# A change to a kernel

A Trainium2 kernel in raw Bass. Each change is traced through the code before it is run; then its result is given, and at the end why.

## The inputs

From the reference program:

~~~python
D_MODEL = 1024
BATCH = 1
SEQ = 256
DEPTH = 2
DEC_BATCH = 8
DEC_SEQ = 1
PAST_LEN = 2048
PAGE_SIZE = 128
PLE_DIM = 256
EPS = 1e-6
ROPE_BASE = 10000.0
CONV_DIM = 512
CONV_WIDTH = 31
CONV_STATE = CONV_WIDTH - 1
RET_HEADS = 4
RET_DK = 128
RET_DV = 256
RET_CHUNK = 128
MLA_HEADS = 8
MLA_Q_LORA = 384
MLA_KV_LORA = 256
MLA_NOPE = 64
MLA_ROPE = 32
MLA_V = 64
MLA_QK = MLA_NOPE + MLA_ROPE
MLA_QBLOCK = 128
D_FF = -(-8 * D_MODEL // (3 * 256)) * 256
IN_SIZES = (2 * CONV_DIM, RET_HEADS * RET_DK, RET_HEADS * RET_DK, RET_HEADS * RET_DV, RET_HEADS * RET_DV,
            MLA_Q_LORA, MLA_KV_LORA, MLA_ROPE, 3 * D_MODEL)
IN_DIM = sum(IN_SIZES)
kernel_name = 'hybrid_conv_retention_mla_decoder_step'
~~~

The reference program's inputs, by name, type and shape:

~~~text
x_prompt: float32 [1, 256, 1024]
x_sample: float32 [8, 1, 1024]
p_prompt: float32 [2, 1, 256, 256]
p_sample: float32 [2, 8, 1, 256]
cache_ckv: float32 [2, 160, 128, 256]
cache_kpe: float32 [2, 160, 128, 32]
state_ret: float32 [2, 8, 4, 128, 256]
state_conv: float32 [2, 8, 30, 512]
page_table: int32 [8, 16]
g_mix: float32 [2, 1024]
w_in: float32 [2, 1024, 7840]
w_dw: float32 [2, 31, 512]
b_dw: float32 [2, 512]
g_cln: float32 [2, 512]
b_cln: float32 [2, 512]
w_conv_out: float32 [2, 512, 1024]
g_rgn: float32 [2, 1024]
w_ret_out: float32 [2, 1024, 1024]
g_qa: float32 [2, 384]
w_uq: float32 [2, 384, 768]
g_qn: float32 [2, 96]
g_kva: float32 [2, 256]
w_uk: float32 [2, 256, 512]
w_uv: float32 [2, 256, 512]
g_kn: float32 [2, 96]
w_mla_out: float32 [2, 512, 1024]
w_out: float32 [2, 1024, 1024]
g_ffn: float32 [2, 1024]
w_gate: float32 [2, 1024, 2816]
w_up: float32 [2, 1024, 2816]
w_down: float32 [2, 2816, 1024]
g_ple: float32 [2, 1024]
w_ple_gate: float32 [2, 1024, 1024]
w_ple_proj: float32 [2, 256, 1024]
~~~

## The kernel

This version passes the check below. Parts that the changes do not touch are left out, as marked.

~~~python
from contextlib import ExitStack
import numpy as np
import concourse.bass as bass
from concourse import mybir
F32 = mybir.dt.float32
F32R = mybir.dt.float32r
I32 = mybir.dt.int32
ALU = mybir.AluOpType
ACT = mybir.ActivationFunctionType
AX = mybir.AxisListType
ds = bass.ds
P = 128
DEPTH, D, TP, NB = 2, 1024, 256, 8
T = TP + NB
KT = D // P
# ... lines 16 to 19 left out
HM, NOPE, ROPE, VD = 8, 64, 32, 64
QK = NOPE + ROPE
QL, KVL = 384, 256
PAST, PAGE = 2048, 128
NT = PAST // PAGE
FF = 2816
FT = FF // P
# ... lines 27 to 31 left out
B0, C0 = {}, {}
NBLK = NCHUNK = 0
for _name, _b, _c in STAGES:
    B0[_name], C0[_name] = NBLK, NCHUNK
    NBLK += _b
    NCHUNK += _c
RING = 4
# ... lines 39 to 48 left out
for _name, _w in (("g_mix", KT), ("g_ffn", KT), ("g_ple", KT), ("w_dw", CT * 32), ("b_dw", CT), ("g_cln", CT),
                  ("b_cln", CT), ("g_rgn", KT), ("g_qa", 3), ("g_kva", 2), ("g_qn", 1), ("g_kn", 1)):
    VEC[_name] = _n
# ... lines 52 to 58 stand in the diff
        base = -(-nc.sbuf_base // 32) * 32
        top = [0]
        names = {}
        def at_offset(name, cols, offset, dt=F32, shape=None):
            names[name] = (offset, cols * 4)
            return nc.alloc_sbuf_tensor_at(name, [P] + (shape or [cols]), dt, offset=base + offset)
        def place(name, shape, dt=F32):
            cols = int(np.prod(shape))
            off = top[0]
            top[0] += -(-cols * 4 // 32) * 32
            return at_offset(name, cols, off, dt, list(shape))
        xT = place("xT", [KT, T])
        h_hi = place("h_hi", [KT, T], F32R)
        h_lo = place("h_lo", [KT, T], F32R)
        w_raw = [place(f"w_raw{r}", [8 * P]) for r in range(RING)]
        w_hi = [place(f"w_hi{r}", [8 * P], F32R) for r in range(RING)]
# ... lines 75 to 78 left out
        pages = place("pages", [NB * NT], I32)
# ... lines 80 to 84 left out
        off_ukt = top[0]
        uk_t = place("uk_t", [HM, 256])
        zt = place("zt", [4, T])
# ... lines 88 to 94 stand in the diff
        qt_hi = place("qt_hi", [NB, 2, HM], F32R)
        qt_lo = place("qt_lo", [NB, 2, HM], F32R)
# ... lines 97 to 105 stand in the diff
        gate = place("gate", [KT, T])
        off_s = top[0]
        s_hi = place("s_hi", [KT, T], F32R)
        s_lo = place("s_lo", [KT, T], F32R)
# ... lines 110 to 115 stand in the diff
        o = off_u
# ... lines 117 to 120 left out
        qk = at_offset("qk", KT * T, o, F32, [KT, T]); o += KT * T * 4
# ... lines 122 to 130 left out
        state = [at_offset(f"state{i}", 1024, off_ukt + 4096 * i, F32, [HR, DV]) for i in range(2)]
# ... lines 132 to 143 stand in the diff
        qa_lo = at_offset("qa_lo", 3 * T, off_s + 3 * T * 4, F32R, [3, T])
        ckvT = at_offset("ckvT", 2 * T, off_s + 6 * T * 4, F32, [2, T])
        km = at_offset("km", HM * T, off_s + 8 * T * 4, F32, [HM, T])
# ... lines 147 to 161 stand in the diff
        assert base + total <= nc.sbuf_usable_end, (base, total, end1, end2, a_end, nc.sbuf_usable_end)
        ctx.enter_context(nc.sbuf_tensor("arena", [P, (base + total - nc.sbuf_base) // 4 + 1], F32))
        bank = [ctx.enter_context(nc.psum_tensor(f"bank{i}", [P, 512], F32)) for i in range(8)]
        DMA = 16
        class Sem:
            def __init__(self, name, per=1, credit=0):
                self.s = ctx.enter_context(nc.semaphore(name))
                self.per, self.credit = per, credit
            def at(self, l, n):
                return l * self.per + (n + self.credit)
        settled = {e: Sem(f"settled_{i}") for i, e in enumerate((nc.sync.engine, nc.gpsimd.engine, nc.tensor.engine, nc.vector.engine))}
        def settle(eng):
            eng.sem_inc(settled[eng.engine].s, 1)
# ... lines 175 to 177 left out
            def one(self):
                self.n += 1
                return 1
# ... lines 181 to 184 left out
        ident = tb("ident", P)
        ones = tb("ones", P)
        tables_loaded = Sem("tables_loaded")
        w_loaded = [Sem(f"w_loaded{r}", 16 * ((NBLK - r + RING - 1) // RING)) for r in range(RING)]
        w_split = Sem("w_split", NBLK, 1)
        w_high = Sem("w_high", NBLK)
        w_begun = Sem("w_begun", NBLK)
        chunk_ready = Sem("chunk_ready", NCHUNK)
        chunk_free = Sem("chunk_free", NCHUNK, 4)
        h_high = Sem("h_high", 3 * KT)
        h_low = Sem("h_low", 3 * KT)
        x_sq = Sem("x_sq", 3 * KT)
        x_sum = Sem("x_sum", 3 * KT)
        x_root = Sem("x_root", 3)
        rstd_ready = Sem("rstd_ready", 3)
        NEXP = 4 + 8 + 24 + FT + 8
        exp_ready = Sem("exp_ready", NEXP)
# ... lines 202 to 242 left out
        gn_root = Sem("gn_root", HR)
# ... lines 244 to 250 stand in the diff
        kvq_sum = Sem("kvq_sum", 2)
# ... lines 252 to 256 left out
        own_stored = Sem("own_stored", 32)
# ... lines 258 to 280 left out
        at_o = Sem("at_o", HM)
# ... lines 282 to 288 stand in the diff
        c_kss = Sem("c_kss", NB)
# ... lines 290 to 308 left out
        t_lat = Sem("t_lat", NB)
        t_fin = Sem("t_fin", NB)
        uvs_ready = Sem("uvs_ready")
        uvs_copied = Sem("uvs_copied")
        mla_high = Sem("mla_high")
        mla_split = Sem("mla_split")
        mix_done = Sem("mix_done", KT)
# ... lines 316 to 321 left out
        p_low = Sem("p_low")
# ... lines 323 to 331 stand in the diff
            sp.dma_start(xT[:, :, :], x_in).then_inc(tables_loaded.s, DMA)
            sp.dma_start(vecs[:, :, :], vec_in).then_inc(tables_loaded.s, DMA)
            sp.dma_start(pages[0:1, :], pages_in).then_inc(tables_loaded.s, DMA)
            sp.wait_ge(tables_loaded.s, 4 * DMA)
            with sp.Fori(0, DEPTH) as l:
# ... lines 337 to 340 left out
                def load_blocks(a, b):
                    whole = (b - a) // RING
                    if whole > 0:
                        with sp.Fori(0, whole) as j:
                            for r in range(RING):
                                load_block(j * RING + (a + r), r, j * RING + (a + r - RING + 1))
                    for n in range(a + whole * RING, b):
                        load_block(n, n % RING, n - RING + 1)
                sp.wait_ge(w_split.s, w_split.at(l, 0))
                sp.dma_start(conv_stage[:, :, :, :], conv_in[ds(l, 1)].rearrange("o p c b w -> (o p) c b w"))\
                    .then_inc(conv_state_loaded.s, DMA)
                for r in range(RING):
                    load_block(r, r, 0)
# ... lines 354 to 360 stand in the diff
                def store_state(b, i):
# ... lines 362 to 376 left out
                    sp.wait_ge(st_stored[i].s, st_stored[i].at(l, 64))
# ... lines 378 to 402 stand in the diff
            for i in range(2):
                sp.wait_ge(st_stored[i].s, DEPTH * 64)
            sp.wait_ge(x_final.s, 1)
            sp.dma_start(y_out, xT[:, :, :]).then_inc(y_stored.s, DMA)
            sp.wait_ge(y_stored.s, DMA)
        @block.gpsimd
# ... lines 409 to 432 stand in the diff
            pe.wait_ge(tables_loaded.s, 4 * DMA)
# ... lines 434 to 438 left out
            with pe.Fori(0, DEPTH) as l:
# ... lines 440 to 457 left out
                def stream_chunk(stage, m, kt, rhs, wait_k=None):
                    t0 = m * kt
                    chunk(C0[stage] + m, C0[stage] + m,
                          [(B0[stage] + (t0 + k) // 8, B0[stage] + (t0 + k) // 8, (t0 + k) % 8 * P) for k in range(kt)],
                          rhs, wait_k=wait_k)
                h = (h_hi, h_lo)
                s_ = (s_hi, s_lo)
                def token_sums(w):
                    for k in range(KT):
                        pe.wait_ge(x_sq.s, x_sq.at(l, w * KT + k + 1))
                        mm(bank[4][:, 0:T], ones, et[:, k % 4, :], start=k == 0, stop=k == KT - 1).then_inc(x_sum.s, 1)
                def h_there(w):
                    return lambda k: pe.wait_ge(h_low.s, h_low.at(l, w * KT + k + 1))
                pe.wait_ge(chunk_free.s, chunk_free.at(l, 0))
                token_sums(0)
# ... lines 473 to 593 left out
                for step in range(HM + 3):
# ... lines 595 to 599 left out
                    if 0 <= hd < HM:
# ... lines 601 to 603 left out
                        mm(bank[4 + hd % 2][0:QK, 0:T], rot, qm[0:QK, hd, :], start=True, stop=True).then_inc(uq_rot.s, 1)
# ... lines 605 to 611 stand in the diff
                    if step < HM:
# ... lines 613 to 648 left out
                for hd in range(HM):
# ... lines 650 to 658 left out
                    if hd:
                        pe.wait_ge(at_oc.s, at_oc.at(l, hd))
                    r = slice(hd % 2 * VD, hd % 2 * VD + VD)
# ... lines 662 to 675 stand in the diff
                            pe.wait_ge(c_ktc.s, c_ktc.at(l, b + 1))
                        elif tp >= 2:
                            pe.wait_ge(c_lo.s, c_lo.at(l, b * 8 + (tp - 1)))
# ... lines 679 to 685 stand in the diff
                    for tp in range(NT // 2):
                        if tp + 1 < NT // 2:
                            turn_pair(tp + 1)
                        pe.wait_ge(c_lo.s, c_lo.at(l, b * 8 + (tp + 1)))
                        if tp == 0:
# ... lines 691 to 697 stand in the diff
                            ins = mm(o, kpeT[:, t // 4, :], q_pe[i][:, t % 4, :], start=False, stop=True)
                            if t == NT - 1:
# ... lines 700 to 709 left out
                def tail_step(tail, step):
# ... lines 711 to 717 left out
                    else:
                        pe.wait_ge(t_p.s, t_p.at(l, b + 1))
                        pe.wait_ge(t_l.s, t_l.at(l, b + 1))
# ... lines 721 to 738 stand in the diff
# ... lines 739 to 744 left out
                with pe.Fori(0, 2) as i:
                    group("gate_c", i, h)
                pe.wait_ge(mla_split.s, mla_split.at(l, 1))
                for m in range(KT):
                    stream_chunk("mla_out", m, 4, (cv_hi, cv_lo))
                with pe.Fori(0, 2) as i:
                    group("w_out", i, s_, lambda k: pe.wait_ge(mix_low.s, mix_low.at(l, k + 1)))
                token_sums(1)
                with pe.Fori(0, 2 * FT // 4) as i:
                    group("ffn_in", i, h, h_there(1))
# ... lines 755 to 763 left out
        def _(act):
            A = act.activation
            def copy(out, in_, **kw):
                return A(out, in_, ACT.Copy, **kw)
            act.sem_inc(v_copied.s, 1)
# ... lines 769 to 774 stand in the diff
                        copy(h_hi[:, k, :], xT[:, k, :], scale=col(gain, k)).then_inc(h_high.s, 1)
                        if k >= 4:
                            act.wait_ge(x_sum.s, x_sum.at(l, w * KT + k - 3))
# ... lines 778 to 807 stand in the diff
                    copy(v_smp[0:NB, ds(i * 512, 512)], bank[6][0:NB, :]).then_inc(v_copied.s, 1)
# ... lines 809 to 821 left out
                for hd in range(HR):
                    act.wait_ge(ret_o.s, ret_o.at(l, hd + 1))
                    copy(oT[:, 2 * hd:2 * hd + 2, 0:TP], bank[6][:, :].rearrange("p (e t) -> p e t", e=2)).then_inc(ret_oc.s, 1)
                    act.wait_ge(ret_st.s, ret_st.at(l, hd + 1))
# ... lines 826 to 831 stand in the diff
                        act.wait_ge(gn_var.s, gn_var.at(l, hd - 1))
                    e = 2 * (hd % 2)
                    A(et[:, e:e + 2, :], oT[:, 2 * hd:2 * hd + 2, :], ACT.Square).then_inc(gn_sq.s, 1)
# ... lines 835 to 853 left out
# ... lines 854 to 866 stand in the diff
                def head_square(k, buf):
                    if k >= 4:
                        act.wait_ge(hn_done.s, hn_done.at(l, k - 3))
                    A(et[0:QK, k % 4, :], buf, ACT.Square).then_inc(hn_sq.s, 1)
                def head_root(k):
# ... lines 872 to 877 stand in the diff
# ... lines 878 to 909 left out
                for hd in range(HM):
# ... lines 911 to 913 left out
                    copy(ap_t[hd % 2][:, :], bank[6][:, 0:3 * P]).then_inc(at_tc.s, 1)
                    act.wait_ge(at_o.s, at_o.at(l, hd + 1))
                    r = slice(hd % 2 * VD, hd % 2 * VD + VD)
                    copy(oM[r, hd // 2, 0:TP], bank[7][r, 0:TP]).then_inc(at_oc.s, 1)
                act.wait_ge(own_stored.s, own_stored.at(l, 32))
                copy(uk_hi[:, :, :], uk[:, :, :]).then_inc(uk_high.s, 1)
                def front(b, i, tail, turn):
                    copy(q_hi[i][:, :, :], qt_hi[:, ds(b, 1)].rearrange("p o c h -> p (o c) h").bitcast(F32))
                    copy(q_lo[i][:, :, :], qt_lo[:, ds(b, 1)].rearrange("p o c h -> p (o c) h").bitcast(F32))
                    for r in range(4):
                        rows = slice(r * ROPE, r * ROPE + ROPE)
# ... lines 925 to 934 stand in the diff
                        act.wait_ge(c_tr.s, c_tr.at(l, b * 8 + (tp + 1)))
                        copy(ct_hi[tp % 2][:, :, :], bank[4 + tp % 2][:, :].rearrange("p (q k) -> p q k", q=4)).then_inc(c_hi.s, 1)
                    high(0)
                    for tp in range(NT // 2):
                        if tp + 1 < NT // 2:
                            high(tp + 1)
                        for u in range(2):
                            t = 2 * tp + u
                            act.wait_ge(c_kn.s, c_kn.at(l, b * NT + (t + 1)))
                            if t == 0:
                                act.wait_ge(c_kss.s, c_kss.at(l, b + 1))
                            elif t >= 2 or tail is not None:
                                act.wait_ge(c_ss.s, c_ss.at(l, b * NT + (t - 1)))
                            A(sq[u][:, :, :], bank[u][:, :].rearrange("p (h n) -> p h n", h=HM), ACT.Square).then_inc(c_sq.s, 1)
                        if tail is not None and tp == 0:
                            tail_root(tail)
                        if tail is not None and tp == 5:
                            tail_exp(tail)
                def tail_root(b):
                    act.wait_ge(t_tot.s, t_tot.at(l, b + 1))
                    A(kn_r[:, :, :], kn_r[:, :, :], ACT.Sqrt, scale=1.0 / QK, bias=EPS).then_inc(t_root.s, 1)
                def tail_exp(b):
                    act.wait_ge(t_shift.s, t_shift.at(l, b + 1))
                    A(pr[:, :, :], sc[:, :, :], ACT.Exp, scale=ATT_SCALE)
# ... lines 959 to 968 stand in the diff
                copy(oM[:, :, TP:T], bank[4][:, 0:4 * NB].rearrange("p (q b) -> p q b", q=4)).then_inc(uvs_copied.s, 1)
                act.wait_ge(uvs_copied.s, uvs_copied.at(l, 1))
# ... lines 971 to 992 stand in the diff
# ... lines 993 to 997 left out
            tt, stt = v.tensor_tensor, v.scalar_tensor_tensor
            def flat(ap):
# ... lines 1000 to 1006 stand in the diff
                def split_x(w, gain):
                    for k in range(KT):
                        v.wait_ge(h_high.s, h_high.at(l, w * KT + k + 1))
                        stt(h_lo[:, k, :], xT[:, k, :], col(gain, k), h_hi[:, k, :].bitcast(F32), ALU.mult, ALU.subtract)\
                            .then_inc(h_low.s, 1)
                    v.wait_ge(x_root.s, x_root.at(l, w + 1))
                    v.reciprocal(rstd[:, :], rstd[:, :]).then_inc(rstd_ready.s, 1)
                    v.wait_ge(rstd_ready.s, rstd_ready.at(l, w + 1))
# ... lines 1015 to 1162 left out
                        v.tensor_scalar(k_mask[i][0:NB, :], k_smp[0:NB, :], tab[0:NB, ds(b + TAB["ident"], 1)], None, ALU.mult)\
# ... lines 1164 to 1285 left out
                def front(b, i, tail):
                    v.wait_ge(c_ksq.s, c_ksq.at(l, b + 1))
                    v.tensor_reduce(sspe[i][:, :], sq[0][:, :, :].rearrange("p h (a r) -> p (h a) r", r=ROPE), AX.X, ALU.add).then_inc(c_kss.s, 1)
                    def low(tp):
                        v.wait_ge(c_hi.s, c_hi.at(l, b * 8 + (tp + 1)))
                        tt(ct_lo[tp % 2][:, :, :], bank[4 + tp % 2][:, :].rearrange("p (q k) -> p q k", q=4),
                           ct_hi[tp % 2][:, :, :].bitcast(F32), ALU.subtract).then_inc(c_lo.s, 1)
                    low(0)
                    for tp in range(NT // 2):
                        if tp + 1 < NT // 2:
                            low(tp + 1)
                        for u in range(2):
                            t = 2 * tp + u
                            v.wait_ge(c_sq.s, c_sq.at(l, b * NT + (t + 1)))
                            v.tensor_reduce(ssq[i][:, t, :], sq[u][:, :, :], AX.X, ALU.add).then_inc(c_ss.s, 1)
                        if tail is not None and tp in (0, 1, 3, 5, 6, 7):
                            tail_step(tail, (0, 1, 3, 5, 6, 7).index(tp))
                def tail_step(tail, step):
# ... lines 1304 to 1309 left out
                    elif step == 1:
                        v.wait_ge(t_root.s, t_root.at(l, b + 1))
# ... lines 1312 to 1318 stand in the diff
                        v.wait_ge(t_mt.s, t_mt.at(l, b + 1))
                        v.tensor_reduce(small[0:HM, 8:9], bank[2][0:HM, 0:P], AX.X, ALU.max).then_inc(dve_step.s, steps.one())
# ... lines 1321 to 1333 left out
                    else:
                        v.wait_ge(t_lat.s, t_lat.at(l, b + 1))
                        tt(small[:, 56:64], bank[2][:, P + 8:P + 16], small[:, 40:48], ALU.add).then_inc(dve_step.s, steps.one())
                        v.wait_ge(dve_step.s, steps.n)
# ... lines 1338 to 1344 stand in the diff
                            ins = tt(lat[:, c, :, ds(b, 1)].rearrange("p h o -> p (h o)"), small[:, 64 + 8 * c:72 + 8 * c], small[:, 56:64], ALU.mult)
                        ins.then_inc(t_fin.s, 1)
# ... lines 1347 to 1355 stand in the diff
                    tail_step((NB - 1, 1), step)
                v.wait_ge(mla_high.s, mla_high.at(l, 1))
                tt(cv_lo[:, 0:4, :], oM[:, :, :], cv_hi[:, 0:4, :].bitcast(F32), ALU.subtract).then_inc(mla_split.s, 1)
                steps_restart()
                v.wait_ge(mla_split.s, mla_split.at(l, 1))
                settle(v)
                gates("gate_c")
# ... lines 1363 to 1439 left out
def kernel(x_prompt, x_sample, p_prompt, p_sample, cache_ckv, cache_kpe, state_ret, state_conv, page_table,
# ... lines 1441 to 1444 left out
    A = np.asarray
# ... lines 1446 to 1460 left out
        uq = A(w_uq[l]).reshape(3, P, HM, QK).transpose(1, 2, 0, 3).reshape(P, HM, 3 * QK)
# ... lines 1462 to 1489 left out
    n_phys = cache_ckv.shape[1]
    arrays = {
# ... lines 1492 to 1495 left out
        "uv": np.stack([A(w_uv[l]).reshape(2, P, 512).transpose(1, 0, 2) for l in L]),
# ... lines 1497 to 1504 stand in the diff
    }
# ... lines 1506 to 1522 left out
~~~

## The check

Each version is built for the chip and then run in the instruction-level simulator with its race detector on. The run must end, and the outputs must be finite and agree with the reference within bounds. A version can fail by a data race, a semaphore race, a deadlock, NaN or inf, wrong values, a read of memory that it has not written, or a refusal by the build. The simulator fills memory that was never written with NaN and refuses most reads of bytes that still belong to an earlier tile.

## Change 1, to the kernel above

~~~diff
--- before.py
+++ after.py
@@ -52,7 +52,7 @@
     _n += _w
 NVEC = _n
 GAMMA = [1.0 - 2.0 ** (-5.0 - h) for h in range(HR)]
-def build(nc, x_in, p_in, stream, uk_in, uv_in, ukt_in, vec_in, tab_in, ckv_in, kpe_in, pages_in, state_in, conv_in,
+def build(nc, x_in, p_in, stream, uk_in, uv_in, ukt_in, vec_in, tab_in, cache_in, pages_in, state_in, conv_in,
           y_out, ckv_out, kpe_out, ret_prompt_out, ret_sample_out, conv_prompt_out, conv_sample_out):
     ctx = ExitStack()
     with ctx:
@@ -88,7 +88,6 @@
         et = place("et", [4, T])
         rstd = place("rstd", [T])
         rsb = place("rsb", [2, T])
-        p_raw = place("p_raw", [2, T])
         kpe_own = place("kpe_own", [T])
         ckv_own = place("ckv_own", [2, NB])
         own = place("own", [HM, NB])
@@ -97,9 +96,9 @@
         qpe4 = place("qpe4", [NB, HM])
         lat = place("lat", [2, HM, NB])
         small = place("small", [96])
-        q_hi = [place(f"q_hi{i}", [2, HM], F32R) for i in range(2)]
-        q_lo = [place(f"q_lo{i}", [2, HM], F32R) for i in range(2)]
-        q_pe = [place(f"q_pe{i}", [4, HM]) for i in range(2)]
+        q_hi = [place(f"q_hi{i}", [2, HM], F32R) for i in range(3)]
+        q_lo = [place(f"q_lo{i}", [2, HM], F32R) for i in range(3)]
+        q_pe = [place(f"q_pe{i}", [4, HM]) for i in range(3)]
         off_mix = top[0]
         mix = place("mix", [KT, T])
         off_g = top[0]
@@ -110,6 +109,7 @@
         off_u = top[0]
         a_hi = at_offset("a_hi", FT * T, off_g, F32R, [FT, T])
         a_lo = at_offset("a_lo", FT * T, off_g + FT * T * 4, F32R, [FT, T])
+        p_raw = at_offset("p_raw", 2 * T, -(-(off_g + 2 * FT * T * 4) // 32) * 32, F32, [2, T])
         p_hi = at_offset("p_hi", 2 * T, off_s, F32R, [2, T])
         p_lo = at_offset("p_lo", 2 * T, off_s + 2 * T * 4, F32R, [2, T])
         yconv = at_offset("yconv", CT * T, off_mix, F32, [CT, T])
@@ -132,12 +132,19 @@
         sT = [at_offset(f"sT{i}", 384, off_ukh + 1536 * i, F32, [384]) for i in range(2)]
         k_mask = [at_offset(f"k_mask{i}", 512, off_ukh + 3072 + 2048 * i, F32, [512]) for i in range(2)]
         ret_stage = at_offset("ret_stage", 1024, names["zt"][0], F32, [HR, DV])
-        ckv = [at_offset(f"ckv{i}", NT * KVL, off_u + 16384 * i, F32, [NT, KVL]) for i in range(2)]
-        kpe = [at_offset(f"kpe{i}", NT * ROPE, off_u + 32768 + 2048 * i, F32, [NT, ROPE]) for i in range(2)]
-        o = off_u + 36864
+        KV = KVL + ROPE
+        cache = [at_offset(f"cache{i}", NT * KV, (off_u, off_u + NT * KV * 4, off_g)[i], F32, [NT, KV]) for i in range(3)]
+        o = off_u + 2 * NT * KV * 4
         vm = at_offset("vm", 2 * 512, o, F32, [2, 512])
-        sq = [at_offset(f"sq{i}", 512, o + 2048 * i, F32, [HM, 64]) for i in range(2)]
-        end2 = o + 4096
+        sq = [at_offset(f"sq{i}", 512, names["et"][0] + 2048 * i, F32, [HM, 64]) for i in range(2)]
+        o += 4096
+        ssq = [at_offset(f"ssq{i}", NT * HM, o + 512 * i, F32, [NT, HM]) for i in range(3)]
+        sspe = [at_offset(f"sspe{i}", NT, o + 1536 + 64 * i, F32, [NT]) for i in range(3)]
+        kn_r = at_offset("kn_r", NT * HM, o + 1728, F32, [NT, HM])
+        sc = at_offset("sc", NT * HM, o + 2240, F32, [NT, HM])
+        pr = at_offset("pr", NT * HM, o + 2752, F32, [NT, HM])
+        kpeT = at_offset("kpeT", 512, o - 4096, F32, [4, P])
+        end2 = o + 3264
         qm = at_offset("qm", HM * T, off_g, F32, [HM, T])
         sqg = at_offset("sqg", 5 * T, off_g, F32, [5, T])
         qa_hi = at_offset("qa_hi", 3 * T, off_s, F32R, [3, T])
@@ -147,15 +154,8 @@
         ap_s = [at_offset(f"ap_s{i}", 384, off_ukh + 1536 * i, F32, [384]) for i in range(2)]
         ap_t = [at_offset(f"ap_t{i}", 384, off_ukh + 3072 + 1536 * i, F32, [384]) for i in range(2)]
         oM = at_offset("oM", 4 * T, names["zt"][0], F32, [4, T])
-        ct_hi = [at_offset(f"ct_hi{i}", 512, off_s + 4096 * i, F32R, [4, P]) for i in range(2)]
-        ct_lo = [at_offset(f"ct_lo{i}", 512, off_s + 4096 * i + 2048, F32R, [4, P]) for i in range(2)]
-        kpeT = at_offset("kpeT", 512, off_s + 8192, F32, [4, P])
-        o = off_g
-        ssq = [at_offset(f"ssq{i}", NT * HM, o + 512 * i, F32, [NT, HM]) for i in range(2)]
-        sspe = [at_offset(f"sspe{i}", NT, o + 1024 + 64 * i, F32, [NT]) for i in range(2)]
-        kn_r = at_offset("kn_r", NT * HM, o + 1152, F32, [NT, HM])
-        sc = at_offset("sc", NT * HM, o + 1664, F32, [NT, HM])
-        pr = at_offset("pr", NT * HM, o + 2176, F32, [NT, HM])
+        ct_hi = [at_offset(f"ct_hi{i}", 512, off_ukt + 4096 * i, F32R, [4, P]) for i in range(2)]
+        ct_lo = [at_offset(f"ct_lo{i}", 512, off_ukt + 4096 * i + 2048, F32R, [4, P]) for i in range(2)]
         cv_hi, cv_lo = s_hi, s_lo
         a_end = off_g + 2 * FT * T * 4
         total = max(end1, end2, a_end)
@@ -244,7 +244,8 @@
         gn_y = Sem("gn_y", HR)
         gn_high = Sem("gn_high", HR)
         gn_low = Sem("gn_low", HR)
-        mla_w_loaded = Sem("mla_w_loaded", 48)
+        mla_w_loaded = Sem("mla_w_loaded", 32)
+        p_loaded = Sem("p_loaded", 16)
         ukt_loaded = Sem("ukt_loaded", 16)
         kvq_act = Sem("kvq_act", 5)
         qa_low = Sem("qa_low")
@@ -282,7 +283,7 @@
         at_oc = Sem("at_oc", HM)
         uk_high = Sem("uk_high")
         uk_low = Sem("uk_low")
-        ck_loaded = [Sem(f"ck_loaded{i}", 4 * 32 * NT) for i in range(2)]
+        ck_loaded = [Sem(f"ck_loaded{i}", 16 * NT * ((NB - i + 2) // 3)) for i in range(3)]
         c_kt = Sem("c_kt", NB)
         c_ktc = Sem("c_ktc", NB)
         c_ksq = Sem("c_ksq", NB)
@@ -323,9 +324,11 @@
         x_final = Sem("x_final")
         dve_step = Sem("dve_step")
         y_stored = Sem("y_stored", 16)
+        SCORES = (6, 7, 3)
         block = ctx.enter_context(nc.Block())
         CUT_RET = (B0["conv_out"] + RING) // RING * RING
         CUT_CACHE = (B0["gate_c"] + RING) // RING * RING
+        CUT_P = B0["ffn_in"] // RING * RING + RING
         @block.sync
         def _(sp):
             sp.dma_start(tab[:, :], tab_in).then_inc(tables_loaded.s, DMA)
@@ -354,7 +357,6 @@
                 load_blocks(RING, CUT_RET)
                 sp.dma_start(uk[:, :, :], uk_in[ds(l, 1)].rearrange("o p c n -> (o p) c n")).then_inc(mla_w_loaded.s, DMA)
                 sp.dma_start(uv[:, :, :], uv_in[ds(l, 1)].rearrange("o p c n -> (o p) c n")).then_inc(mla_w_loaded.s, DMA)
-                sp.dma_start(p_raw[:, :, :], p_in[ds(l, 1)].rearrange("o p c n -> (o p) c n")).then_inc(mla_w_loaded.s, DMA)
                 def load_state(b, i):
                     sp.dma_start(state[i][:, :, :], state_in[ds(l * NB + b, 1)].rearrange("o h d e -> d (o h) e"))\
                         .then_inc(st_loaded[i].s, DMA)
@@ -378,25 +380,32 @@
                 sp.wait_ge(st_o.s, st_o.at(l, NB))
                 sp.dma_start(uk_t[0:NOPE, :, :], ukt_in[ds(l, 1)].rearrange("o p c n -> (o p) c n")).then_inc(ukt_loaded.s, DMA)
                 load_blocks(CUT_RET, CUT_CACHE)
+                n_phys = cache_in.shape[0] // DEPTH
                 def load_cache(b, i):
-                    for t in range(NT):
-                        page = sp.value_load(pages[0:1, ds(b * NT + t, 1)], min_val=0, max_val=ckv_in.shape[0] // DEPTH - 1)
-                        src = page + l * (ckv_in.shape[0] // DEPTH)
-                        sp.dma_start(ckv[i][:, t, :], ckv_in[ds(src, 1)].rearrange("o p c -> (o p) c")).then_inc(ck_loaded[i].s, DMA)
-                        sp.dma_start(kpe[i][:, t, :], kpe_in[ds(src, 1)].rearrange("o p c -> (o p) c")).then_inc(ck_loaded[i].s, DMA)
+                    with sp.Fori(0, NT // 4) as g:
+                        for u in range(4):
+                            page = sp.value_load(pages[0:1, ds(g * 4 + (b * NT + u), 1)], min_val=0, max_val=n_phys - 1)
+                            sp.dma_start(cache[i][:, ds(g * 4 + u, 1), :].rearrange("p t c -> p (t c)"),
+                                         cache_in[ds(page + l * n_phys, 1)].rearrange("o p c -> (o p) c")).then_inc(ck_loaded[i].s, DMA)
                 sp.wait_ge(gn_low.s, gn_low.at(l, HR))
                 sp.wait_ge(gn_high.s, gn_high.at(l, HR))
                 sp.wait_ge(ret_stored.s, ret_stored.at(l, DMA))
                 settle(sp)
-                for i in range(2):
-                    load_cache(i, i)
-                with sp.Fori(0, NB // 2 - 1) as j:
-                    for i in range(2):
-                        sp.wait_ge(t_lat.s, t_lat.at(l, j * 2 + (i + 1)))
-                        sp.wait_ge(c_ksq.s, c_ksq.at(l, j * 2 + (i + 1)))
-                        settle(sp)
-                        load_cache(j * 2 + (i + 2), i)
-                load_blocks(CUT_CACHE, NBLK)
+                load_cache(0, 0)
+                load_cache(1, 1)
+                sp.wait_ge(at_oc.s, at_oc.at(l, HM))
+                sp.wait_ge(own_stored.s, own_stored.at(l, 32))
+                settle(sp)
+                load_cache(2, 2)
+                for b in range(3, NB):
+                    sp.wait_ge(t_lat.s, t_lat.at(l, b - 2))
+                    sp.wait_ge(c_ksq.s, c_ksq.at(l, b - 2))
+                    settle(sp)
+                    load_cache(b, b % 3)
+                load_blocks(CUT_CACHE, CUT_P)
+                sp.wait_ge(t_fin.s, t_fin.at(l, NB))
+                sp.dma_start(p_raw[:, :, :], p_in[ds(l, 1)].rearrange("o p c n -> (o p) c n")).then_inc(p_loaded.s, DMA)
+                load_blocks(CUT_P, NBLK)
             sp.wait_ge(conv_stored.s, DEPTH * 32)
             sp.wait_ge(ret_stored.s, DEPTH * DMA)
             sp.wait_ge(own_stored.s, DEPTH * 32)
@@ -409,24 +418,15 @@
         def _(pool):
             pool.sem_inc(w_split.s, 1)
             with pool.Fori(0, DEPTH) as l:
-                def cut(n, turn, r):
-                    ld = w_loaded[r]
-                    pool.wait_ge(ld.s, turn * DMA + ld.at(l, DMA))
-                    settle(pool)
-                    pool.tensor_copy(w_hi[r][:, :], w_raw[r][:, :]).then_inc(w_high.s, 1)
+                def cut_low(n, r):
                     pool.wait_ge(w_high.s, w_high.at(l, n + 1))
                     pool.tensor_tensor(w_lo[r][:, :], w_raw[r][:, :], w_hi[r][:, :].bitcast(F32), ALU.subtract)\
                         .then_inc(w_split.s, 1)
-                pool.wait_ge(chunk_free.s, chunk_free.at(l, 0))
-                for r in range(RING):
-                    cut(r, 0, r)
-                with pool.Fori(1, NBLK // RING) as j:
+                with pool.Fori(0, NBLK // RING) as j:
                     for r in range(RING):
-                        pool.wait_ge(w_begun.s, w_begun.at(l, j * RING + (r - RING + 2)))
-                        cut(j * RING + r, j, r)
+                        cut_low(j * RING + r, r)
                 for n in range(NBLK // RING * RING, NBLK):
-                    pool.wait_ge(w_begun.s, w_begun.at(l, n - RING + 2))
-                    cut(n, n // RING, n % RING)
+                    cut_low(n, n % RING)
         @block.tensor
         def _(pe):
             mm = pe.matmul
@@ -605,7 +605,7 @@
                     hd = step - 3
                     if hd >= 0:
                         head_sum(hd, bank[6 + hd % 2])
-                pe.wait_ge(mla_w_loaded.s, mla_w_loaded.at(l, 48))
+                pe.wait_ge(mla_w_loaded.s, mla_w_loaded.at(l, 32))
                 pe.wait_ge(q_roped.s, q_roped.at(l, HM))
                 pe.wait_ge(ckv_ready.s, ckv_ready.at(l, 1))
                 for step in range(HM + 2):
@@ -662,14 +662,13 @@
                     mm(bank[7][r, 0:TP], vm[:, 0, hd * VD:hd * VD + VD], ap_t[hd % 2][:, 0:TP], start=True, stop=False)
                     mm(bank[7][r, P:TP], vm[:, 1, hd * VD:hd * VD + VD], ap_t[hd % 2][:, TP:TP + P], start=False, stop=True)\
                         .then_inc(at_o.s, 1)
-                def front(b, i, tail):
+                def front(b, i, tail, turn):
                     ck = ck_loaded[i]
-                    turn = b // 2 if isinstance(b, int) else tail[2]
-                    pe.wait_ge(ck.s, turn * (32 * NT) + ck.at(l, 32 * NT))
+                    pe.wait_ge(ck.s, ck.at(l, (turn + 1) * (DMA * NT)))
                     if tail is not None:
                         pe.wait_ge(c_lo.s, c_lo.at(l, b * 8))
                     for g in range(4):
-                        ins = pe.transpose(bank[5][:, g * P:g * P + P], kpe[i][:, 4 * g:4 * g + 4, :].rearrange("p t r -> p (t r)"), ident)
+                        ins = pe.transpose(bank[5][:, g * P:g * P + P], cache[i][:, 4 * g:4 * g + 4, KVL:KV], ident)
                     ins.then_inc(c_kt.s, 1)
                     def turn_pair(tp):
                         if tp == 1:
@@ -679,7 +678,7 @@
                         for u in range(2):
                             for c in range(2):
                                 q = 2 * u + c
-                                ins = pe.transpose(bank[4 + tp % 2][:, q * P:q * P + P], ckv[i][:, 2 * tp + u, c * P:c * P + P], ident)
+                                ins = pe.transpose(bank[4 + tp % 2][:, q * P:q * P + P], cache[i][:, 2 * tp + u, c * P:c * P + P], ident)
                         ins.then_inc(c_tr.s, 1)
                     turn_pair(0)
                     pe.wait_ge(c_q.s, c_q.at(l, b + 1))
@@ -691,7 +690,7 @@
                             pe.wait_ge(c_ktc.s, c_ktc.at(l, b + 1))
                         for u in range(2):
                             t = 2 * tp + u
-                            o = bank[6 + i][:, t * HM:t * HM + HM]
+                            o = bank[SCORES[i]][:, t * HM:t * HM + HM]
                             for c in range(2):
                                 q = 2 * u + c
                                 three(o, (ct_hi[tp % 2][:, q, :], ct_lo[tp % 2][:, q, :]), (q_hi[i][:, c, :], q_lo[i][:, c, :]), c == 0, False)
@@ -721,18 +720,18 @@
                         mm(bank[2][:, P + 8:P + 16], ones, small[:, 48:56], start=True, stop=True)
                         for c in range(2):
                             for t in range(NT):
-                                ins = mm(bank[3][:, c * HM:c * HM + HM], ckv[i][:, t, c * P:c * P + P], pr[:, t, :],
+                                ins = mm(bank[2][:, P + 16 + c * HM:P + 24 + c * HM], cache[i][:, t, c * P:c * P + P], pr[:, t, :],
                                          start=t == 0, stop=t == NT - 1)
                         ins.then_inc(t_lat.s, 1)
                 pe.wait_ge(chunk_free.s, chunk_free.at(l, C0["gate_c"]))
                 pe.wait_ge(at_tc.s, at_tc.at(l, HM))
                 pe.wait_ge(at_oc.s, at_oc.at(l, HM))
                 pe.wait_ge(uk_low.s, uk_low.at(l, 1))
-                front(0, 0, None)
-                with pe.Fori(0, NB // 2 - 1) as j:
-                    front(j * 2 + 1, 1, (j * 2, 0, j))
-                    front(j * 2 + 2, 0, (j * 2 + 1, 1, j + 1))
-                front(NB - 1, 1, (NB - 2, 0, NB // 2 - 1))
+                front(0, 0, None, 0)
+                with pe.Fori(0, 2) as j:
+                    for u in range(3):
+                        front(j * 3 + (u + 1), (u + 1) % 3, (j * 3 + u, u), j + (u + 1) // 3)
+                front(NB - 1, 1, (NB - 2, 0), 2)
                 for step in range(3):
                     tail_step((NB - 1, 1), step)
                 pe.wait_ge(t_fin.s, t_fin.at(l, NB))
@@ -769,6 +768,13 @@
             act.wait_ge(tables_loaded.s, 4 * DMA)
             act.wait_ge(q_pe_zeroed.s, 1)
             with act.Fori(0, DEPTH) as l:
+                def cut(j, n_static):
+                    r = n_static % RING
+                    if n_static >= RING:
+                        act.wait_ge(w_begun.s, w_begun.at(l, j * RING + (n_static - RING + 2)))
+                    ld = w_loaded[r]
+                    act.wait_ge(ld.s, ld.at(l, j * DMA + (n_static // RING + 1) * DMA))
+                    copy(w_hi[r][:, :], w_raw[r][:, :]).then_inc(w_high.s, 1)
                 def split_x(w, gain, there):
                     for k in range(KT):
                         there(k)
@@ -778,30 +784,40 @@
                         A(et[:, k % 4, :], xT[:, k, :], ACT.Square).then_inc(x_sq.s, 1)
                     act.wait_ge(x_sum.s, x_sum.at(l, (w + 1) * KT))
                     A(rstd[:, :], bank[4][:, 0:T], ACT.Sqrt, scale=1.0 / D, bias=EPS).then_inc(x_root.s, 1)
-                def exps(stage, i, slots):
+                def exps(stage, i, slots, cuts=True):
                     for r in slots:
+                        if cuts:
+                            cut(i, B0[stage] + r + 3)
                         act.wait_ge(chunk_free.s, chunk_free.at(l, i * 4 + (C0[stage] + r + 1)))
                         A(et[:, r, :], zt[:, r, :], ACT.Exp, scale=-1.0).then_inc(exp_ready.s, 1)
                 act.wait_ge(vec_ready.s, vec_ready.at(l, 1))
-                split_x(0, "g_mix", lambda k: None)
+                act.wait_ge(chunk_free.s, chunk_free.at(l, 0))
+                split_x(0, "g_mix", lambda k: cut(0, k) if k < 3 else None)
                 act.wait_ge(conv_state_loaded.s, conv_state_loaded.at(l, DMA))
                 copy(u_smp[:, :, :, 0:30], conv_stage[:, :, :, :]).then_inc(conv_state_placed.s, 1)
                 for c in range(CT):
                     ins = A(yconv[:, c, :], tb("rope_c", T), ACT.Identity, scale=0.0, bias=col("b_dw", c))
                 ins.then_inc(conv_biased.s, 1)
                 with act.Fori(0, 2) as i:
-                    exps("glu", i, (1, 3))
+                    for r in (1, 3):
+                        cut(i, B0["glu"] + r + 2)
+                        exps("glu", i, (r,))
                 act.wait_ge(u_ready.s, u_ready.at(l, 1))
                 copy(conv_new[:, :, :, :], u_smp[:, :, :, 1:31]).then_inc(conv_new_ready.s, 1)
                 act.wait_ge(conv_new_ready.s, conv_new_ready.at(l, 1))
                 act.dma_start(conv_sample_out[ds(l, 1)].rearrange("o p c b w -> (o p) c b w"), conv_new[:, :, :, :]).then_inc(conv_stored.s, DMA)
                 act.dma_start(conv_prompt_out[ds(l, 1)].rearrange("o p c w -> (o p) c w"), u_ext[:, :, TP:TP + 30]).then_inc(conv_stored.s, DMA)
+                with act.Fori(0, 2) as i:
+                    for r in range(4):
+                        cut(i, B0["qk"] + r + 3)
                 act.wait_ge(k_turned.s, k_turned.at(l, 1))
                 for hd in range(HR):
                     for c in range(2):
                         copy(k_nat[:, c, hd * P:hd * P + P], bank[4 + c][:, hd * P:hd * P + P], scale=tb("kdec", 1, c * HR + hd))
                 copy(k_smp[0:NB, :], bank[6][0:NB, :]).then_inc(k_copied.s, 1)
                 with act.Fori(0, 2) as i:
+                    for r in range(4):
+                        cut(i, B0["v"] + r + 3)
                     act.wait_ge(v_turned.s, v_turned.at(l, i + 1))
                     for c in range(2):
                         copy(v_nat[:, c, ds(i * 512, 512)], bank[4 + c][:, :])
@@ -826,6 +842,8 @@
                     copy(ret_stage[:, hd, :], bank[7][:, 0:DV]).then_inc(ret_stc.s, 1)
                 act.wait_ge(ret_stc.s, ret_stc.at(l, HR))
                 act.dma_start(ret_prompt_out[ds(l, 1)].rearrange("o h d e -> d (o h) e"), ret_stage[:, :, :]).then_inc(ret_stored.s, DMA)
+                for n in range(B0["conv_out"], B0["gate_b"]):
+                    cut(0, n + 3)
                 def gn_square(hd):
                     act.wait_ge(gn_c.s, gn_c.at(l, hd + 1))
                     if hd >= 2:
@@ -854,13 +872,18 @@
                 gn_hi(3)
                 with act.Fori(0, 2) as i:
                     exps("gate_b", i, range(4))
+                with act.Fori(0, 2) as i:
+                    for r in range(4):
+                        cut(i, B0["ret_out"] + r + 3)
                 for m in range(5):
+                    cut(0, B0["kvq"] + m + 3)
                     act.wait_ge(chunk_free.s, chunk_free.at(l, C0["kvq"] + m + 1))
                     z = zt[:, (0, 1, 2, 3, 0)[m], :]
                     ins = A(sqg[:, m, :], z, ACT.Square)
                     if m < 3:
                         ins = copy(qa_hi[:, m, :], z, scale=col("g_qa", m))
                     ins.then_inc(kvq_act.s, 1)
+                cut(0, B0["kvq"] + 5 + 3)
                 for n, width in enumerate((QL, KVL)):
                     act.wait_ge(kvq_sum.s, kvq_sum.at(l, n + 1))
                     A(rsb[:, n, :], bank[4 + n][:, 0:T], ACT.Sqrt, scale=1.0 / width, bias=EPS).then_inc(kvq_root.s, 1)
@@ -872,6 +895,8 @@
                     act.wait_ge(hn_sum.s, hn_sum.at(l, k + 1))
                     A(et[0:QK, k % 4, :], bank[6 + k % 2][0:QK, 0:T], ACT.Sqrt, scale=1.0 / QK, bias=EPS).then_inc(hn_root.s, 1)
                 for step in range(HM + 2):
+                    if step in (0, 3, 6):
+                        cut(0, B0["uq"] + step // 3 + 3)
                     if step < HM:
                         act.wait_ge(q_roped.s, q_roped.at(l, step + 1))
                         head_square(step, qm[0:QK, step, :])
@@ -925,10 +950,10 @@
                         ins = copy(q_pe[i][rows, r, :], qpe4[rows, ds(b, 1), :].rearrange("p o h -> p (o h)"))
                     ins.then_inc(c_q.s, 1)
                     ck = ck_loaded[i]
-                    act.wait_ge(ck.s, turn * (32 * NT) + ck.at(l, 32 * NT))
+                    act.wait_ge(ck.s, ck.at(l, (turn + 1) * (DMA * NT)))
                     if tail is not None:
                         act.wait_ge(c_ss.s, c_ss.at(l, b * NT))
-                    A(sq[0][:, :, :].rearrange("p h n -> p (h n)"), kpe[i][:, :, :].rearrange("p t r -> p (t r)"), ACT.Square).then_inc(c_ksq.s, 1)
+                    A(sq[0][:, :, :].rearrange("p h (a r) -> p (h a) r", r=ROPE), cache[i][:, :, KVL:KV], ACT.Square).then_inc(c_ksq.s, 1)
                     act.wait_ge(c_kt.s, c_kt.at(l, b + 1))
                     copy(kpeT[:, :, :], bank[5][:, :].rearrange("p (g k) -> p g k", g=4)).then_inc(c_ktc.s, 1)
                     def high(tp):
@@ -959,10 +984,10 @@
                     A(small[:, 40:48], small[:, 32:40], ACT.Exp, scale=ATT_SCALE).then_inc(t_p.s, 1)
                 act.wait_ge(qt_low.s, qt_low.at(l, 1))
                 front(0, 0, None, 0)
-                with act.Fori(0, NB // 2 - 1) as j:
-                    front(j * 2 + 1, 1, j * 2, j)
-                    front(j * 2 + 2, 0, j * 2 + 1, j + 1)
-                front(NB - 1, 1, NB - 2, NB // 2 - 1)
+                with act.Fori(0, 2) as j:
+                    for u in range(3):
+                        front(j * 3 + (u + 1), (u + 1) % 3, j * 3 + u, j + (u + 1) // 3)
+                front(NB - 1, 1, NB - 2, 2)
                 tail_root(NB - 1)
                 tail_exp(NB - 1)
                 act.wait_ge(uvs_ready.s, uvs_ready.at(l, 1))
@@ -971,22 +996,36 @@
                 copy(cv_hi[:, 0:4, :], oM[:, :, :]).then_inc(mla_high.s, 1)
                 with act.Fori(0, 2) as i:
                     exps("gate_c", i, range(4))
-                act.wait_ge(mix_done.s, mix_done.at(l, KT))
                 for k in range(KT):
+                    if k % 2 == 0:
+                        cut(0, B0["mla_out"] + k // 2 + 3)
+                    act.wait_ge(mix_done.s, mix_done.at(l, k + 1))
                     copy(s_hi[:, k, :], mix[:, k, :]).then_inc(mix_high.s, 1)
-                split_x(1, "g_ffn", lambda k: act.wait_ge(chunk_free.s, chunk_free.at(l, C0["w_out"] + k + 1)))
+                def out_there(k):
+                    cut(0, B0["w_out"] + k + 3)
+                    act.wait_ge(chunk_free.s, chunk_free.at(l, C0["w_out"] + k + 1))
+                split_x(1, "g_ffn", out_there)
                 with act.Fori(0, 2 * FT // 4) as i:
                     exps("ffn_in", i, (0,))
                     for u in range(2):
+                        cut(i, B0["ffn_in"] + 2 * u + 1 + 3)
                         act.wait_ge(ffn_a.s, ffn_a.at(l, i * 2 + (u + 1)))
                         copy(a_hi[:, ds(i * 2 + u, 1), :].rearrange("p o t -> p (o t)"), zt[:, 2 * u, :]).then_inc(ffn_high.s, 1)
                         if u == 0:
                             exps("ffn_in", i, (2,))
-                split_x(2, "g_ple", lambda k: act.wait_ge(chunk_free.s, chunk_free.at(l, C0["ffn_out"] + k + 1)))
-                act.wait_ge(mla_w_loaded.s, mla_w_loaded.at(l, 48))
+                def down_there(m):
+                    for n in range(-(-m * FT // 8), -(-(m + 1) * FT // 8)):
+                        cut(0, B0["ffn_out"] + n + 3)
+                    act.wait_ge(chunk_free.s, chunk_free.at(l, C0["ffn_out"] + m + 1))
+                split_x(2, "g_ple", down_there)
+                act.wait_ge(p_loaded.s, p_loaded.at(l, DMA))
                 copy(p_hi[:, :, :], p_raw[:, :, :]).then_inc(p_high.s, 1)
-                with act.Fori(0, 2) as i:
-                    exps("ple_gate", i, range(4))
+                for r in range(KT):
+                    n = B0["ple_gate"] + r + 3
+                    if n < NBLK:
+                        cut(0, n)
+                    act.wait_ge(chunk_free.s, chunk_free.at(l, C0["ple_gate"] + r + 1))
+                    A(et[:, r % 4, :], zt[:, r % 4, :], ACT.Exp, scale=-1.0).then_inc(exp_ready.s, 1)
         @block.vector
         def _(v):
             steps = Steps()
@@ -1000,7 +1039,7 @@
                 return ap.rearrange("p o t -> p (o t)")
             v.wait_ge(tables_loaded.s, 4 * DMA)
             v.sem_inc(chunk_free.s, 4)
-            for i in range(2):
+            for i in range(3):
                 ins = v.memset(q_pe[i][:, :, :], 0.0)
             ins.then_inc(q_pe_zeroed.s, 1)
             with v.Fori(0, DEPTH) as l:
@@ -1312,7 +1351,7 @@
                         v.reciprocal(kn_r[:, :, :], kn_r[:, :, :]).then_inc(dve_step.s, steps.one())
                         v.wait_ge(dve_step.s, steps.n)
                         v.wait_ge(c_sc.s, c_sc.at(l, b + 1))
-                        tt(sc[:, :, :], bank[6 + i][:, 0:NT * HM].rearrange("p (t h) -> p t h", t=NT), kn_r[:, :, :], ALU.mult).then_inc(dve_step.s, steps.one())
+                        tt(sc[:, :, :], bank[SCORES[i]][:, 0:NT * HM].rearrange("p (t h) -> p t h", t=NT), kn_r[:, :, :], ALU.mult).then_inc(dve_step.s, steps.one())
                         v.wait_ge(dve_step.s, steps.n)
                         v.tensor_reduce(small[:, 0:8], sc[:, :, :].rearrange("p t h -> p h t"), AX.X, ALU.max).then_inc(t_mx.s, 1)
                     elif step == 2:
@@ -1338,7 +1377,7 @@
                         v.reciprocal(small[:, 56:64], small[:, 56:64]).then_inc(dve_step.s, steps.one())
                         v.wait_ge(dve_step.s, steps.n)
                         for c in range(2):
-                            stt(small[:, 64 + 8 * c:72 + 8 * c], small[:, 40:48], ckv_own[:, c, ds(b, 1)], bank[3][:, c * HM:c * HM + HM],
+                            stt(small[:, 64 + 8 * c:72 + 8 * c], small[:, 40:48], ckv_own[:, c, ds(b, 1)], bank[2][:, P + 16 + c * HM:P + 24 + c * HM],
                                       ALU.mult, ALU.add).then_inc(dve_step.s, steps.one())
                         v.wait_ge(dve_step.s, steps.n)
                         for c in range(2):
@@ -1347,9 +1386,9 @@
                 steps_restart()
                 front(0, 0, None)
                 steps_restart()
-                with v.Fori(0, NB // 2 - 1) as j:
-                    front(j * 2 + 1, 1, (j * 2, 0))
-                    front(j * 2 + 2, 0, (j * 2 + 1, 1))
+                with v.Fori(0, 2) as j:
+                    for u in range(3):
+                        front(j * 3 + (u + 1), (u + 1) % 3, (j * 3 + u, u))
                     steps_restart()
                 front(NB - 1, 1, (NB - 2, 0))
                 for step in range(6):
@@ -1497,8 +1536,7 @@
         "ukt": np.stack([A(w_uk[l]).reshape(KVL, HM, NOPE).transpose(2, 1, 0) for l in L]),
         "vec": np.stack([vectors(l) for l in L]).transpose(1, 0, 2),
         "tab": constants(),
-        "ckv": A(cache_ckv).reshape(DEPTH * n_phys, PAGE, KVL),
-        "kpe": A(cache_kpe).reshape(DEPTH * n_phys, PAGE, ROPE),
+        "cache": np.concatenate([A(cache_ckv), A(cache_kpe)], 3).reshape(DEPTH * n_phys, PAGE, KVL + ROPE),
         "pages": A(page_table).reshape(1, NB * NT),
         "state": A(state_ret).reshape(DEPTH * NB, HR, DK, DV),
         "conv": A(state_conv).reshape(DEPTH, NB, TAPS - 1, CT, P).transpose(0, 4, 3, 1, 2),
~~~

### Trace

1. Hunks in order.
- `build` takes one `cache_in`; the host concatenates ckv and kpe (width 288).
- `p_raw` leaves its own place and goes to `off_g + 2*FT*T*4`.
- `q_hi`, `q_lo`, `q_pe` become triple.
- `cache[0..2]` sit at `off_u`, `off_u+18432`, `off_g`. `sq` moves into `et`; `ssq`, `sspe`, `kn_r`, `sc`, `pr` move past `vm`; `kpeT` onto `vm`; `ct_hi`/`ct_lo` onto `off_ukt`.
- Semaphores: `mla_w_loaded` 32, new `p_loaded` 16, three `ck_loaded`.
- `SCORES = (6, 7, 3)`, `CUT_P`; SP's cache loop and late `p_raw` load.
- The high weight cut moves from Pool to ACT (`cut`), placed by hand in every stage.
- PE, ACT and DVE fronts rotate over three slots; the latent sum moves from bank 3 to bank 2, columns 144 to 159.
- ACT's `mix_done` wait moves inside the `s_hi` loop; `ple_gate` is unrolled.

2. Cache counts. `16*NT*((NB-i+2)//3)` gives 3, 3, 2 loads of 256 for slots 0, 1, 2. Batches 0,3,6 / 1,4,7 / 2,5 match. The front at j=0,u=0 is b=1, slot 1, turn 0. At j=0,u=2 it is b=3, slot 0, turn 1. At j=1,u=2 it is b=6, slot 0, turn 2, tail (5,2). The last is b=7, slot 1, turn 2. Each wait is `(turn+1)*256`, the full sum, as the Trainium skill's DMA page requires. The counts close.

3. SBUF moves. One cache slot is 16*288*4 = 18432 bytes, so slots 0 and 1 end at `off_u+36864`, where `vm` begins. `sq` needs 4096 of `et`'s 4224 bytes. `ct` needs 8192, the size of `uk_t`, and ACT waits `qt_low` first. `kpeT` overwrites `vm` only after `c_kt`, which PE issues after `at_oc` for all heads. `ssq` through `pr` end at 3264 past `vm`. `p_raw` falls inside cache slot 1, and SP waits `t_fin.at(l, NB)` before loading it. These close. Does slot 2 at `off_g` meet a late reader of `qm` or `km`? SP waits `at_oc` and `own_stored`, and PE's printed code shows no later read; the DVE lines there are left out.

4. PSUM. Bank 3 as a score bank: PE waits `chunk_free.at(l, C0["gate_c"])`, so older chunks are evacuated. The latent groups in bank 2 run one after another, each with its own start and stop, and DVE reads after `t_lat`. The next tail's writes depend on a later DVE step. No bank conflict appears.

5. The kpe transpose now takes `cache[i][:, 4*g:4*g+4, KVL:KV]`, a [128,4,32] operand with row step 288. Partitions still come from dim 0. Whether the builder wants two dims here is not settled by the printed lines. A small build risk stays.

6. ACT cuts, early stages. `split_x(0)` cuts 0, 1, 2. Taking `B0["glu"]` as 0, glu trip i=0 cuts 3, 4, 5, 6 and trip i=1 cuts 7, 8, 9, 10. Is block 7 cut without a `w_begun` wait, since `n_static` is 3? Yes, the `if n_static >= RING` test skips it. But trip 0 ended with `chunk_free` for chunk 3, so PE has finished block 3 before `w_hi[3]` is overwritten. `w_loaded` asks (1+1)*16 = 32, the second load of ring 3. That closes it. Pool's `w_lo` write follows `w_high`, hence the same ordering.

7. ACT cuts, middle. uq cuts gate_c blocks 0, 1, 2 before the cache stage. If any were loaded after the cache, SP and ACT would wait on each other. Stages before gate_c are multiples of 4 blocks except kvq (6) and uq (3), as far as the printed shapes tell, so `B0["gate_c"]` is 1 mod 4 and `CUT_CACHE` includes exactly three of its blocks. No deadlock there. The conv_out cuts precede `gn_square` on ACT; PE's order there is left out.

8. ACT cuts, late. ffn_in trip i cuts offsets 3, 4, 5, 6, eleven times, 44 blocks. `down_there(0)` cuts 3, 4, 5; the last of these waits for ffn_out block 2 to begin, and chunk 0 (tiles 0 to 21) begins it. `down_there(1)` covers 3 to 5 plus 3, and chunk 1 reaches block 5. ple stops at `NBLK`. These counts close.

9. The mla_out loop. Before, ACT did `act.wait_ge(mix_done.s, mix_done.at(l, KT))` once, then wrote all `s_hi`. Now it waits `mix_done.at(l, k + 1)` and does `copy(s_hi[:, k, :], mix[:, k, :])`. What else lives in `s_hi`? The layout says `cv_hi, cv_lo = s_hi, s_lo`. ACT filled `cv_hi[:, 0:4, :]` with the attention output under `mla_high`, and PE runs `for m in range(KT): stream_chunk("mla_out", m, 4, (cv_hi, cv_lo))`. All eight chunks read `cv_hi[:, 0..3, :]` as the moving operand.

10. Run it. At k=0 ACT executes `cut(0, B0["mla_out"] + 3)`, which waits until mla_out block 0 has begun. It then waits `mix_done` 1. The semaphore has `KT` increments per layer, so value 1 marks the first mix chunk, not the eighth. ACT overwrites `s_hi[:, 0, :]`, which is `cv_hi[:, 0, :]`. PE still owes chunks whose k=0 matmuls read those bytes.
Could something hold ACT until chunk 7 is read? At k=2 the cut waits for block 1 to begin, that is chunk 2. At k=3 there is no cut, and `mix_done` 4 leaves chunks 4 to 7 free to be reading `cv_hi[:, 3, :]`. Could PE be wholly ahead? It has four chunk banks, released by `chunk_free`, so nothing forces chunk 7 to finish before mix chunk 0.
The exact DVE lines that increment `mix_done` are left out, but a count of KT and the former wait for all KT fit one increment per chunk. The old full wait ordered all eight chunks before the write; the new one does not.

11. Does this loop also hang? With k=0, 2, 4, 6 the cuts wait for blocks 0 to 3 of mla_out, which chunks 0, 2, 4, 6 begin. PE can proceed, so it runs on and the conflict is reached. `w_out` cuts follow the same pattern.

12. Weighing. Cache slots, banks, counts and ring lead close on the printed lines. The strided transpose operand and the unseen PE order around conv_out are minor doubts. The decisive place is step 10: ACT's write of `s_hi[:, k, :]` and PE's reads of `cv_hi` share bytes, with no wait between. The expected failure is a data race in the mla_out stage of the first layer, reported before any wrong values can be compared.

Verdict before the run: it fails with a data race (chance of passing: 7 in 100).

### Result

The version was refused by the build.

~~~text
AssertionError: matmul: the stationary operand (lhsT) lowers to [[4608, 128], [288, 4], [1, 32]], which must be a [K, M] pattern with exactly one free dimension (got 3 dims including the partition dim); slice or rearrange lhsT so its free dims merge (the compiler back end: "RHS AP can only have one free dimension")
  line 1550, in kernel: build(nc, *args)
  line 430, in build: @block.tensor
  line 730, in _: front(0, 0, None, 0)
  line 671, in front: ins = pe.transpose(bank[5][:, g * P:g * P + P], cache[i][:, 4 * g:4 * g + 4, KVL:KV], ident)
~~~

## Trying a fix

The build refuses lhsT as [[4608, 128], [288, 4], [1, 32]]. A row of `cache[i]` is 16 * 288 = 4608 elements. `KVL:KV` takes 32 of each page's 288, so four pages leave a gap of 256 and cannot merge. The old `kpe[i]` had pages 32 apart, merging to 128. The changed `pe.transpose` line sets it off; step 5 only doubted it. The repair here is packed rotary columns before the transpose, with one joined page DMA kept. ACT can gather them into the unused second half of `vm`, under `c_q`. The other printed transpose slices one page and is sound. Step 10's overlap is separate: `s_hi` is `cv_hi`, so copies after `mix_done` k + 1 likely overtake later chunks' reads. The cuts stay on ACT, ahead of the copies; the full wait returns.

~~~diff
--- before.py
+++ after.py
@@ -145,4 +145,5 @@
         pr = at_offset("pr", NT * HM, o + 2752, F32, [NT, HM])
         kpeT = at_offset("kpeT", 512, o - 4096, F32, [4, P])
+        kpe_nat = at_offset("kpe_nat", 512, o - 2048, F32, [NT, ROPE])
         end2 = o + 3264
         qm = at_offset("qm", HM * T, off_g, F32, [HM, T])
@@ -668,6 +669,7 @@
                     if tail is not None:
                         pe.wait_ge(c_lo.s, c_lo.at(l, b * 8))
+                    pe.wait_ge(c_q.s, c_q.at(l, b + 1))
                     for g in range(4):
-                        ins = pe.transpose(bank[5][:, g * P:g * P + P], cache[i][:, 4 * g:4 * g + 4, KVL:KV], ident)
+                        ins = pe.transpose(bank[5][:, g * P:g * P + P], kpe_nat[:, 4 * g:4 * g + 4, :].rearrange("p t r -> p (t r)"), ident)
                     ins.then_inc(c_kt.s, 1)
                     def turn_pair(tp):
@@ -682,5 +684,4 @@
                         ins.then_inc(c_tr.s, 1)
                     turn_pair(0)
-                    pe.wait_ge(c_q.s, c_q.at(l, b + 1))
                     for tp in range(NT // 2):
                         if tp + 1 < NT // 2:
@@ -949,7 +950,8 @@
                         rows = slice(r * ROPE, r * ROPE + ROPE)
                         ins = copy(q_pe[i][rows, r, :], qpe4[rows, ds(b, 1), :].rearrange("p o h -> p (o h)"))
-                    ins.then_inc(c_q.s, 1)
                     ck = ck_loaded[i]
                     act.wait_ge(ck.s, ck.at(l, (turn + 1) * (DMA * NT)))
+                    ins = copy(kpe_nat[:, :, :], cache[i][:, :, KVL:KV])
+                    ins.then_inc(c_q.s, 1)
                     if tail is not None:
                         act.wait_ge(c_ss.s, c_ss.at(l, b * NT))
@@ -997,8 +999,8 @@
                 with act.Fori(0, 2) as i:
                     exps("gate_c", i, range(4))
+                for k in range(0, KT, 2):
+                    cut(0, B0["mla_out"] + k // 2 + 3)
+                act.wait_ge(mix_done.s, mix_done.at(l, KT))
                 for k in range(KT):
-                    if k % 2 == 0:
-                        cut(0, B0["mla_out"] + k // 2 + 3)
-                    act.wait_ge(mix_done.s, mix_done.at(l, k + 1))
                     copy(s_hi[:, k, :], mix[:, k, :]).then_inc(mix_high.s, 1)
                 def out_there(k):
~~~

The packed operand has one free dimension of 128. `c_q` orders the gather before PE, and ACT's `c_kt` wait orders PE before the next gather; ACT has waited for `at_o` of all heads, so `vm` is dead. No space or count is added. The four mla_out cuts wait only for blocks that PE can begin, so the full `mix_done` wait can end. The risk is left-out readers under cache slot 2, `sq` or `p_raw`, which the build error hid. Chance of passing: 66 in 100.

The patched version deadlocked.

~~~text
DeadlockException: Deadlock detected!
simulate(): machine quiescent with 42 timeline(s) still parked — deadlock:
  core 0 I-13863: parked on SemWait { wait: SyncWait { sync_type: semaphore, id: 109, ant_name: Some("w_split"), wait_mode: sem_ge_reg, wait_value: None, wait_reg: Some("SP_tmp_1566") }, receive_overhead_ns: 0 }
  core 0 I-13869: parked on DeviceAcquire { device: Engine { engine: Pool, component: WAIT_STAGE }, role: OTHER, parts: DeviceParts { mask: 65535, mode: 0 } }
  core 0 I-14544: parked on SemWait { wait: SyncWait { sync_type: semaphore, id: 112, ant_name: Some("chunk_ready"), wait_mode: sem_ge_reg, wait_value: None, wait_reg: Some("DVE_tmp_13437") }, receive_overhead_ns: 11 }
[cut]
~~~

### A second try, on top of the first

The build now accepts the kernel, so the refusal is gone; a hang that it hid shows. The message, cut after three waits, has `w_split`, Pool's wait stage and `chunk_ready` parked; ACT's and PE's are not shown. The cause is `down_there` inside `split_x(2)`. At k = 4 ACT waits for `x_sum`, which PE likely raises only after all eight ffn_out chunks, as with w_out. By then the cuts end at block 13 + 3 = 16 of ffn_out, while 176 tiles need blocks 0 to 21. Chunk 6 holds tiles 132 to 153 and needs block 17. In `out_there` one block per chunk reaches block 7 by k = 4, just enough. Step 8's count closes in total, not in order. All ffn_out cuts must precede the `x_sum` waits; hoisting them changes no count.

~~~diff
--- before.py
+++ after.py
@@ -1016,7 +1016,7 @@
                         if u == 0:
                             exps("ffn_in", i, (2,))
+                for n in range(KT * FT // 8):
+                    cut(0, B0["ffn_out"] + n + 3)
                 def down_there(m):
-                    for n in range(-(-m * FT // 8), -(-(m + 1) * FT // 8)):
-                        cut(0, B0["ffn_out"] + n + 3)
                     act.wait_ge(chunk_free.s, chunk_free.at(l, C0["ffn_out"] + m + 1))
                 split_x(2, "g_ple", down_there)
~~~

The hoisted loop makes the same 22 cuts in the same order. Each waits only for a block three earlier to begin, and the chunks are likely evacuated by DVE without ACT, so PE can finish ffn_out and raise `x_sum`. The later ple_gate cuts continue unchanged. What remains is a race in the aliased regions, a second misplaced cut in a left-out order, or a stage between ffn_out and ple_gate that breaks the count. Chance of passing: 74 in 100.

The patched version passed the check.

The pass bears out both causes. The second rests on left-out lines for PE's and DVE's order. The patch cures both faults for the check; it was not run on a chip. Restoring the full `mix_done` wait, untested alone, gives up copying `s_hi` during mla_out. Of the 22 hoisted cuts, only those through block 21 must precede the `x_sum` waits; the last three are past ffn_out. The hoist also holds all of `split_x(2)` on ACT until ffn_out block 21 has begun, which is more order than the hang required. "Wait only for blocks that PE can begin" in the first try and "waits only for a block three earlier" in the second leave out `w_loaded`, for which `cut` also waits.

## Why change 1 failed

A stationary operand has one free dimension. That rule is the message's, which quotes the compiler back end. With an inner step of 1, as here, two dims that are each longer than 1 merge only where the outer step equals the inner length. The former separate `kpe[i]` protected this transpose: its pages lay back to back, and `.rearrange("p t r -> p (t r)")` made one run.

For the deadlock, an engine that runs in order may not wait for a result that needs its own later work. Before the change Pool made the high cuts in its own stream, so ACT's `x_sum` wait held back no weights. With the cuts on ACT, every block that PE needs before raising `x_sum` has to be cut ahead of that wait.

On a chip. The build refuses this version, so no program exists and nothing reaches a chip.

The trace in hindsight. Step 5 reached the line and wrote out "a [128,4,32] operand with row step 288", then left "a small build risk". It did not ask why the removed line carried `.rearrange("p t r -> p (t r)")` and the new one does not. A refusal also precedes any race, so step 12 ranked it wrongly.

Step 10's race was never run, since the first try restored the full wait. It is likely real: the first four slices of `s_hi` are the attention output that the later mla_out chunks read.

Step 8 closed too soon. It matched the number of cuts to the number of blocks but did not place them against the `x_sum` wait in `split_x`. Step 12's "ring lead close" rests on the same gap.

To carry over. When two buffers are merged into one with a longer row, recompute the steps of every slice used as a stationary matmul or transpose operand. If both free dims are longer than 1 and the outer step no longer equals the inner length times the inner step, the free dims do not merge and the build refuses the operand (`DoubleRow` apart). When work moves to another engine's in-order stream, check at each wait there that the work done so far is enough for the awaited event, not just that the totals agree.
